# A change to a kernel

A Trainium2 kernel in raw Bass. Each change is traced through the code before it is run; then its result is given, and at the end why.

## The inputs

From the reference program:

~~~python
D_MODEL = 1024
BATCH = 1
SEQ = 256
DEPTH = 2
CHUNK = 64
PLE_DIM = 256
EPS = 1e-6
N_EVEN = (DEPTH + 1) // 2
N_ODD = DEPTH // 2
MIX_WIDTH = D_MODEL
A_HEADS = 8
A_HEAD_DIM = MIX_WIDTH // 2 // A_HEADS
A_WIDTH = A_HEADS * A_HEAD_DIM
GMLP_BLOCK = 128
B_WIDTH = MIX_WIDTH - A_WIDTH
CONV_W = 3
AB_IN = 2 * A_WIDTH + 3 * B_WIDTH
C_HEAD_DIM = 128
C_HEADS = D_MODEL // C_HEAD_DIM
C_WIDTH = C_HEADS * C_HEAD_DIM
D_FF = ((8 * D_MODEL // 3 + 127) // 128) * 128
N_EXPERTS = 8
TOP_K = 2
E_FF = 7 * D_MODEL // 2
kernel_name = "hybrid_gmlp_shortconv_hgrn2_moe_trunk"
_drawn_inputs = setup_inputs
def setup_inputs(seed: int = 0) -> dict:
    key = jax.random.key(seed)
    ks = iter(jax.random.split(key, 32))
    f32 = jnp.float32
    def nrm(shape, scale):
        return jax.random.normal(next(ks), shape, f32) * scale
    return {
        "x": nrm((BATCH, SEQ, D_MODEL), 1.0),
        "p": nrm((DEPTH, BATCH, SEQ, PLE_DIM), 1.0),
        "norm_g": 1.0 + nrm((DEPTH, 4, D_MODEL), 0.1),
        "w_in_ab": nrm((N_EVEN, D_MODEL, AB_IN), D_MODEL ** -0.5),
        "a_ln_g": 1.0 + nrm((N_EVEN, A_WIDTH), 0.1),
        "a_ln_b": nrm((N_EVEN, A_WIDTH), 0.1),
        "a_ws": nrm((N_EVEN, A_HEADS, GMLP_BLOCK, GMLP_BLOCK), GMLP_BLOCK ** -0.5),
        "a_bs": 1.0 + nrm((N_EVEN, A_HEADS, GMLP_BLOCK), 0.1),
        "b_conv": nrm((N_EVEN, CONV_W, B_WIDTH), CONV_W ** -0.5),
        "w_out_ab": nrm((N_EVEN, MIX_WIDTH, D_MODEL), MIX_WIDTH ** -0.5),
        "ffn_w_gu": nrm((N_EVEN, D_MODEL, 2 * D_FF), D_MODEL ** -0.5),
        "ffn_w_down": nrm((N_EVEN, D_FF, D_MODEL), D_FF ** -0.5),
        "w_in_c": nrm((N_ODD, D_MODEL, 4 * C_WIDTH), D_MODEL ** -0.5),
        "lb_param": nrm((DEPTH, C_WIDTH), 0.5),
        "c_onorm_g": 1.0 + nrm((N_ODD, C_WIDTH), 0.1),
        "w_out_c": nrm((N_ODD, C_WIDTH, D_MODEL), C_WIDTH ** -0.5),
        "w_router": nrm((N_ODD, D_MODEL, N_EXPERTS), D_MODEL ** -0.5),
        "b_router": nrm((N_ODD, N_EXPERTS), 0.01),
        "e_w_gu": nrm((N_ODD, N_EXPERTS, D_MODEL, 2 * E_FF), D_MODEL ** -0.5),
        "e_w_down": nrm((N_ODD, N_EXPERTS, E_FF, D_MODEL), E_FF ** -0.5),
        "ple_w_proj": nrm((DEPTH, PLE_DIM, D_MODEL), PLE_DIM ** -0.5),
        "ple_w_gate": nrm((DEPTH, D_MODEL, D_MODEL), D_MODEL ** -0.5),
    }
def setup_inputs(seed=0):
    import zlib
    import numpy as np
    out = dict(_drawn_inputs(seed))
    spreads = {}
    factors = {}
    for name, (base, spread) in spreads.items():
        noise = np.random.default_rng([zlib.crc32(name.encode()), seed]).standard_normal(out[name].shape)
        drawn = base * np.exp(spread * noise) if base else spread * noise
        out[name] = __import__('jax').numpy.asarray(drawn.astype(out[name].dtype))
    for name, factor in factors.items():
        out[name] = (out[name] * factor).astype(out[name].dtype)
    return out
~~~

## The kernel

This version passes the check below. Parts that the changes do not touch are left out, as marked.

~~~python
from contextlib import ExitStack
import concourse.bass as bass
from concourse import mybir
ALU = mybir.AluOpType
ACT = mybir.ActivationFunctionType
AXX = mybir.AxisListType.X
F32 = mybir.dt.float32
F32R = mybir.dt.float32r
BF16 = mybir.dt.bfloat16
I32 = mybir.dt.int32
U8 = mybir.dt.uint8
P = 128
RING = 6
RAW = 3
GW = 2048
HW = GW // 2
N = 512
EPS = 1e-6
V_N00, V_N02, V_N10, V_N12, V_LB0, V_LB1, V_ABS, V_CONV, V_COLS = 0, 8, 16, 24, 32, 40, 48, 56, 68
def trunk(nc, x_d, pT_d, columns_d, norm_g, w_in_ab, a_ln_g, a_ln_b, wsT_d, w_out_ab, ffn_w_gu,
          ffn_w_down, w_in_c, c_onorm_g, w_out_c, w_router, b_router, e_w_gu, e_w_down,
          ple_w_proj, ple_w_gate, out_d):
    _, SEQ, D = x_d.shape
    T = SEQ // P
    KT = D // P
    HK = KT // 2
    FF = ffn_w_down.shape[1]
    FB = FF // 256
    E = e_w_down.shape[1]
    EF = e_w_down.shape[2]
    EU = EF // N
    ITEM = 6 * EU
    XTRA = T * P * 2 // (P + 1)
    ITEMS = E + XTRA
    HEADS, HD = 8, 128
    AH, AD = wsT_d.shape[1], a_ln_g.shape[1] // wsT_d.shape[1]
    AW = AH * AD
    G_AB = 0
    G_OUT = G_AB + 2 * 5
    G_FFN = G_OUT + 4
    G_PLE0 = G_FFN + 3 * FB
    G_INC = G_PLE0 + 5
    G_OUTC = G_INC + 16
    G_MOE = G_OUTC + 4
    assert G_MOE % RING == 0 and ITEM % RING == 0 and G_MOE % RAW == 0
    with ExitStack() as ctx:
        def sb(name, shape, dt=F32):
            return ctx.enter_context(nc.sbuf_tensor(name, shape, dt))
        def sem(name):
            return ctx.enter_context(nc.semaphore(name))
        raw = sb("raw", [P, RAW, GW])
        w_hi = sb("w_hi", [P, RING, GW], F32R)
        w_lo = sb("w_lo", [P, RING, GW], F32R)
        x = sb("x", [P, T, D])
        xn = sb("xn", [P, T, D])
# ... lines 56 to 60 left out
        SC = sb("SC", [P, 9 * 1024 + 8])
        ident = sb("ident", [P, P])
        ones = sb("ones", [P, P])
        before = sb("before", [P, P])
        iota_c = sb("iota_c", [P, P])
        seg = sb("seg", [P, 7, P], U8)
        zeros = sb("zeros", [P, N], BF16)
        junk = sb("junk", [P, T * D], BF16)
        vcol = sb("vcol", [P, V_COLS])
        wr_hi = sb("wr_hi", [P, KT, E], F32R)
        wr_lo = sb("wr_lo", [P, KT, E], F32R)
        br = sb("br", [P, E])
        ss = sb("ss", [P, 8])
        nr = sb("nr", [P, 3, 16])
        lbc = sb("lbc", [P, 4, HEADS])
        rt = sb("rt", [P, 384])
        tab = sb("tab", [P, 2, T, ITEMS + 2])
        selT = sb("selT", [P, T, P], F32R)
        cur = sb("cur", [P, 2, T])
        itab = sb("itab", [1, 8], I32)
        PS = ctx.enter_context(nc.psum_tensor("PS", [P, 8, N], F32))
        def area(k, n=1):
            return SC[:, 1024 * k:1024 * (k + n)]
        wr = SC[:, 1024:1024 + KT * E].rearrange("p (k e) -> p k e", k=KT)
        av = area(0).rearrange("p (t n) -> p t n", t=T)
        xb = area(1).rearrange("p (t n) -> p t n", t=T)
        bg = area(2).rearrange("p (t n) -> p t n", t=T)
        wsT = area(4).rearrange("p (h i) -> p h i", h=AH)
        lng = SC[:, 5 * 1024:5 * 1024 + AW]
        lnb = SC[:, 5 * 1024 + AW:6 * 1024]
        vc = area(6).rearrange("p (t n) -> p t n", t=T)
        sq = area(7).rearrange("p (t n) -> p t n", t=T)
        cT = SC[:, 8 * 1024:8 * 1024 + HK * (SEQ + 2)].rearrange("p (k s) -> p k s", k=HK)
        conv = area(6).rearrange("p (k s) -> p k s", k=HK)
        ybT = area(7).rearrange("p (k s) -> p k s", k=HK)
        uu = xn[:, 0, :].rearrange("p (t n) -> p t n", t=T)
        ya = xn[:, 1, :].rearrange("p (t n) -> p t n", t=T)
        yg = (area(5).rearrange("p (c n) -> p c n", c=2), area(8).rearrange("p (c n) -> p c n", c=2))
        sg = SC[:, 3 * 1024:3 * 1024 + N]
        hh = SC[:, 3 * 1024 + N:4 * 1024]
        pT_in = SC[:, 4 * 1024 + 512:5 * 1024]
        pgate = area(6, 2).rearrange("p (t c n) -> p t c n", t=T, c=2)
        qT = area(0, 2).rearrange("p (h s) -> p h s", h=HEADS)
        kT = area(2, 2).rearrange("p (h s) -> p h s", h=HEADS)
        attn = area(4, 2).rearrange("p (h t n) -> p h t n", h=HEADS, t=T)
        attx = area(6).rearrange("p (h n) -> p h n", h=HEADS)
        iv = area(7, 2).rearrange("p (t n) -> p t n", t=T)
        f_nat = area(4, 2).rearrange("p (t n) -> p t n", t=T)
        q_nat = area(7, 2).rearrange("p (t n) -> p t n", t=T)
        fT = xn[:, :, :].rearrange("p t n -> p (t n)").rearrange("p (h s) -> p h s", h=HEADS)
        tot = area(6)
        oo = area(0, 2).rearrange("p (t n) -> p t n", t=T)
        osq = area(2, 2)
        gg = xn
        acc = area(0, 2).rearrange("p (t n) -> p t n", t=T)
        ye_hi, ye_lo = xT_hi[:, :, P:2 * P], xT_lo[:, :, P:2 * P]
        sel = SC[:, 4 * 1024:4 * 1024 + T * P].rearrange("p (t c) -> p t c", t=T)
        x_full = [sem(f"x_full{t}") for t in range(T)]
        raw_full = [(sem(f"raw_full{i}a"), sem(f"raw_full{i}b")) for i in range(RAW)]
        hi_done, lo_done, used = sem("hi_done"), sem("lo_done"), sem("used")
        gain_full, gain_free = sem("gain_full"), sem("gain_free")
        columns_full, router_full, ws_full, ln_full, p_full = (
            sem("columns_full"), sem("router_full"), sem("ws_full"), sem("ln_full"), sem("p_full"))
        consts, seg_in = sem("consts"), sem("seg_in")
        s_wsE, s_wr = sem("wsT_ready"), sem("wr_split")
        xT_psum, xT_act, xT_ready = sem("xT_psum"), sem("xT_act"), sem("xT_ready")
        xn_ready = sem("xn_ready")
        ss_ready, rstd_ready = sem("ss_ready"), sem("rstd_ready")
        y_squared, weighed = sem("y_squared"), sem("weighed")
        x_ready = sem("x_ready")
        v_gelu, vn_ready, xb_ready, c_ready, bg_ready, u_ready = (
            sem("v_gelu"), sem("vn_ready"), sem("xb_ready"), sem("c_ready"), sem("bg_ready"), sem("u_ready"))
        cT_psum, cT_ready, bgT_psum, yb_ready, gm_done, ya_ready = (
            sem("cT_psum"), sem("cT_ready"), sem("bgT_psum"), sem("yb_ready"), sem("gm_done"), sem("ya_ready"))
        yT_psum, ybT_ready, yb_act, ya_act, yaT_ready = sem("yT_psum"), sem("ybT_ready"), sem("yb_act"), sem("ya_act"), sem("yaT_ready")
        y_tile0 = sem("y_tile0")
        silu_done, h_ready, cur_step = sem("silu_done"), sem("h_ready"), sem("cur_step")
        hT_psum, hT_act, hT_ready = sem("hT_psum"), sem("hT_act"), sem("hT_ready")
        pT_act, pT_ready = sem("pT_act"), sem("pT_ready")
        gate_act = sem("gate_act")
        f_evac, q_evac, i_evac, g_evac = (
            sem("f_evac"), sem("q_evac"), sem("i_evac"), sem("g_evac"))
        fT_psum, fT_act, k_ready, qT_psum, qT_act = (
            sem("fT_psum"), sem("fT_act"), sem("k_ready"), sem("qT_psum"), sem("qT_act"))
        qk_ready, at_done = sem("qk_ready"), sem("at_done")
        o_done, o_sq, o_ready = sem("o_done"), sem("o_sq"), sem("o_ready")
        exp_ask, exp_done = sem("exp_ask"), sem("exp_done")
        lg_done, lg_max, lg_exp, sel_cnt, cnt_done, table_ready = (
            sem("lg_done"), sem("lg_max"), sem("lg_exp"), sem("sel_cnt"), sem("cnt_done"), sem("table_ready"))
        sel_ready, tsel_psum, selT_ready = sem("sel_ready"), sem("tsel_psum"), sem("selT_ready")
        gat_done, xg_act, xg_ready = sem("gathered"), sem("xg_act"), sem("xg_ready")
        ye_act, ye_ready, sc_done, acc_done = sem("ye_act"), sem("ye_ready"), sem("scattered"), sem("acc_done")
        act_step, dve_step, pool_step = sem("act_step"), sem("dve_step"), sem("pool_step")
        stored = sem("stored")
        block = ctx.enter_context(nc.Block())
        @block.sync
        def _(sp):
            def load(g, src, turns=0):
                for s in range(2):
                    part = slice(s * HW, (s + 1) * HW)
                    if g >= RAW:
                        sp.wait_ge(lo_done, turns * 2 * RING + (2 * (g - RAW) + s + 1))
                    sp.dma_start(raw[:, g % RAW, part], src[:, part]).then_inc(raw_full[g % RAW][s], 16)
            for t in range(T):
                sp.dma_start(x[:, t, :], x_d[0, t * P:(t + 1) * P, :]).then_inc(x_full[t], 16)
            sp.dma_start(vcol[:, :], columns_d).then_inc(columns_full, 16)
            g = G_AB
            for c in (1, 2, 3, 4, 0):
                for h in range(2):
                    load(g, w_in_ab[2 * c + h])
                    g += 1
            for h in (1, 0):
                for c in range(2):
                    load(g, w_out_ab[2 * c + h])
                    g += 1
            def load_gu(g, b, turns=0):
                for h in range(2):
                    load(g + h, ffn_w_gu[bass.ds(2 * b + h, 1), :, :].rearrange("g p n -> p (g n)"), turns)
            def load_down(g, b, turns=0):
                load(g, ffn_w_down[0][bass.ds(b * 256, 256), :].rearrange("(p r) n -> p (r n)", p=P), turns)
            load_gu(g, 0)
            with sp.Fori(0, (FB - 1) // 2) as it:
                for j in range(2):
                    load_gu(G_FFN + 2 + 3 * j, 2 * it + j + 1, it)
                    load_down(G_FFN + 4 + 3 * j, 2 * it + j, it)
            load_down(G_PLE0 - 1, FB - 1)
            def load_ple(layer, g, turns=0):
                load(g, ple_w_proj[layer].rearrange("(p r) n -> p (r n)", p=P), turns)
                for j in range(4):
                    load(g + 1 + j, ple_w_gate[4 * layer + j], turns)
            load_ple(0, G_PLE0)
            g = G_INC
            for c in (2, 3, 0, 1, 4, 5, 6, 7):
                for h in range(2):
                    load(g, w_in_c[2 * c + h])
                    g += 1
            for c in range(2):
                for h in range(2):
                    load(g, w_out_c[2 * c + h])
                    g += 1
            dn = e_w_down[0].rearrange("e f n -> e (f n)")
            def unit_gu(g, e, u, turns):
                for q in range(4):
                    src = e_w_gu[bass.ds(e, 1), bass.ds(u * 4 + q, 1), :, :]
                    load(g + q, src.rearrange("e g p n -> p (e g n)"), turns)
            def unit_down(g, e, u, turns):
                for j in range(2):
                    src = dn[bass.ds(e, 1), bass.ds(u * (N * D) + j * 256 * D, 256 * D)]
                    load(g + j, src.rearrange("e (p m) -> p (e m)", p=P), turns)
            def load_item(i, e, following):
                with sp.Fori(0, EU - 1) as u:
                    unit_gu(G_MOE + 4, e, u + 1, i * EU + u)
                    unit_down(G_MOE + 8, e, u, i * EU + u)
                if following is not None:
                    unit_gu(G_MOE + ITEM - 2, following, 0, i * EU)
                    unit_down(G_MOE + ITEM + 2, e, EU - 1, i * EU)
                else:
                    unit_down(G_MOE + ITEM - 2, e, EU - 1, i * EU)
            unit_gu(G_MOE, 0, 0, 0)
            with sp.Fori(0, E - 1) as i:
                load_item(i, i, i + 1)
            sp.wait_ge(table_ready, 1)
            last_item = sp.value_load(itab[0:1, 0:1], min_val=E - 1, max_val=ITEMS - 1)
            with sp.If(last_item > E - 1):
                with sp.Fori(E - 1, last_item) as i:
                    e = sp.value_load(itab[0:1, bass.ds(i - (E - 2), 1)], min_val=0, max_val=E - 1)
                    following = sp.value_load(itab[0:1, bass.ds(i - (E - 3), 1)], min_val=0, max_val=E - 1)
                    load_item(i, e, following)
            e = sp.value_load(itab[0:1, bass.ds(last_item - (E - 2), 1)], min_val=0, max_val=E - 1)
            load_item(last_item, e, None)
            load_ple(1, G_MOE, last_item * EU + EU)
            sp.wait_ge(x_ready, 6 * T)
            for t in range(T):
                sp.dma_start(out_d[0, t * P:(t + 1) * P, :], x[:, t, :]).then_inc(stored, 16)
            sp.wait_ge(stored, 16 * T)
        @block.gpsimd
        def _(pool):
            count = [0]
            def step(ins):
                count[0] += 1
                ins.then_inc(pool_step, 1)
                pool.wait_ge(pool_step, count[0])
            step(pool.memset(ident[:, :], 0.0))
            step(pool.affine_select(out=ident[:, :], in_=ident[:, :], compare_op=ALU.not_equal, fill=1.0, base=0,
                                    pattern=[[-1, P]], channel_multiplier=1))
            step(pool.memset(ones[:, :], 1.0))
            step(pool.affine_select(out=before[:, :], in_=ones[:, :], compare_op=ALU.is_gt, fill=0.0, base=0,
                                    pattern=[[1, P]], channel_multiplier=-1))
            pool.memset(zeros[:, :], 0.0).then_inc(consts, 1)
            pool.iota(iota_c[:, :].bitcast(I32), pattern=[[1, P]], base=0, channel_multiplier=0).then_inc(seg_in, 1)
            pool.iota(rt[:, 0:P].bitcast(I32), pattern=[[0, P]], base=0, channel_multiplier=1).then_inc(seg_in, 1)
            pool.wait_ge(lo_done, 2)
            pool.dma_start(wr[:, :, :], w_router).then_inc(router_full, 16)
            pool.dma_start(br[:, :], b_router[0:1, :].broadcast_to([P, E])).then_inc(router_full, 16)
            pool.dma_start(wsT, wsT_d).then_inc(ws_full, 16)
            pool.dma_start(lng, a_ln_g[0:1, :].broadcast_to([P, AW])).then_inc(ln_full, 16)
            pool.dma_start(lnb, a_ln_b[0:1, :].broadcast_to([P, AW])).then_inc(ln_full, 16)
            gains = [norm_g[0, 1:2], norm_g[0, 3:4], c_onorm_g[0:1], norm_g[1, 1:2], norm_g[1, 3:4]]
            for n, v in enumerate(gains):
                if n:
                    pool.wait_ge(gain_free, n)
                pool.dma_start(gain[:, :], v.broadcast_to([P, D])).then_inc(gain_full, 16)
                if n == 1:
                    pool.dma_start(pT_in, pT_d[0]).then_inc(p_full, 16)
                if n == 4:
                    pool.dma_start(pT_in, pT_d[1]).then_inc(p_full, 16)
        @block.tensor
        def _(pe):
            def split_matmul(out, a_hi, a_lo, b_hi, b_lo, start, stop):
                pe.matmul(out, a_hi, b_hi, start=start, stop=False, skip_group_check=True)
                pe.matmul(out, a_lo, b_hi, start=False, stop=False, skip_group_check=True)
                return pe.matmul(out, a_hi, b_lo, start=False, stop=stop, skip_group_check=True)
            banks_of = ((0, 1), (2, 3), (4, 5), (6, 7), (4, 6), (5, 7))
            OUT = 4
            def part(g, s, t, pair, h, first, last):
                for j in (2 * s, 2 * s + 1):
                    r = slice(j * N, (j + 1) * N)
                    tok = slice(t * P, (t + 1) * P)
                    m = split_matmul(PS[:, banks_of[pair][t], :], xT_hi[:, HK * h + j, tok], xT_lo[:, HK * h + j, tok],
                                     w_hi[:, g % RING, r], w_lo[:, g % RING, r],
                                     first and j == 0, last and j == HK - 1)
                return m
            def half_granule(g, pair, h, first, last, turns=0):
                for s in range(2):
                    pe.wait_ge(lo_done, turns * 2 * RING + (2 * g + s + 1))
                    for t in range(T):
                        m = part(g, s, t, pair, h, first, last)
                    m.then_inc(used, 1)
            def tile_by_tile(granules, ready, turn=(), closing=False, turns=0):
                for t in range(T):
                    if ready is not None:
                        pe.wait_ge(xT_ready, ready + t + 1)
                    for g, pair, h, first, last in granules:
                        if g == granules[-1][0] and t < len(turn):
                            turn[t]()
                        for s in range(2):
                            if t == 0:
                                pe.wait_ge(lo_done, turns * 2 * RING + (2 * g + s + 1))
                            m = part(g, s, t, pair, h, first, last)
                            if t == T - 1:
                                m.then_inc(used, 1)
                    if t == 0 and closing:
                        m.then_inc(y_tile0, 1)
            def turn_x(src, t):
                for b in range(2):
                    for j in range(HK):
                        kt = HK * b + j
                        m = pe.transpose(PS[:, 4 + 2 * t + b, j * P:(j + 1) * P], src[:, t, kt * P:(kt + 1) * P],
                                         ident[:, :])
                    m.then_inc(xT_psum, 1)
            def turn_xn(n, t):
                pe.wait_ge(xn_ready, T * n + t + 1)
                turn_x(xn, t)
# ... lines 314 to 354 left out
            def clear(banks):
                for b in banks:
                    pe.matmul(PS[:, b, :], zeros[:, 0:P], zeros[:, :], start=True, stop=False, skip_group_check=True)
            def ffn_gu(g, turns=0):
                half_granule(g, 0, 0, True, False, turns)
                half_granule(g + 1, 0, 1, False, True, turns)
            def ffn_turn(n):
                pe.wait_ge(h_ready, n)
                hv = hh.rearrange("p (t q r) -> p t r q", t=T, r=2)
                for r in range(2):
                    for t in range(T):
                        c = (r * T + t) * P
                        m = pe.transpose(PS[:, 2, c:c + P], hv[:, t, r, :], ident[:, :])
                m.then_inc(hT_psum, 1)
            def ffn_down(g, n, turns=0):
                pe.wait_ge(hT_ready, n)
                for r in range(2):
                    pe.wait_ge(lo_done, turns * 2 * RING + (2 * g + r + 1))
                    for c in range(2):
                        for t in range(T):
                            a = slice((r * T + t) * P, (r * T + t + 1) * P)
                            w = slice(r * D + c * N, r * D + (c + 1) * N)
                            m = split_matmul(PS[:, 4 + 2 * t + c, :], hT_hi[:, a], hT_lo[:, a],
                                             w_hi[:, g % RING, w], w_lo[:, g % RING, w], False, False)
                    m.then_inc(used, 1)
            def ffn_last(g, n):
                pe.wait_ge(hT_ready, n)
                pe.wait_ge(lo_done, 2 * g + 2)
                for t in range(T):
                    for r in range(2):
# ... lines 385 to 403 left out
            def ple(layer, g, turned, following, turns=0):
# ... lines 405 to 407 left out
                for kk in range(2):
                    pe.wait_ge(lo_done, turns * 2 * RING + (2 * g + kk + 1))
                    for c in range(2):
                        for t in range(T):
# ... lines 412 to 416 left out
                def turn(t):
                    pe.wait_ge(x_ready, turned + t + 1)
                    turn_x(x, t)
                turn(0)
# ... lines 421 to 423 left out
            def proj(n, evac=None):
                c, h = n // 2, n % 2
                if evac:
                    pe.wait_ge(*evac)
                half_granule(G_INC + n, c % 2, h, h == 0, h == 1)
            def turn_heads(src, signal):
                for hd in range(HEADS):
                    for t in range(T):
                        c = (hd % 2) * SEQ + t * P
                        m = pe.transpose(PS[:, 4 + hd // 2, c:c + P], src[:, t, hd * P:(hd + 1) * P], ident[:, :])
                    if hd % 2:
                        m.then_inc(signal, 1)
            def level(n):
                pe.wait_ge(qk_ready, n + 1)
                for hd in range(HEADS):
                    for t in range(T):
                        tok = slice(t * P, (t + 1) * P)
                        c = (hd % 2) * SEQ + t * P
                        m = pe.matmul(PS[:, 4 + hd // 2, c:c + P], kT[:, hd, tok], qT[:, hd, tok],
                                      start=True, stop=True, skip_group_check=True)
                m.then_inc(at_done, 1)
# ... lines 445 to 487 left out
            def turn_o(t):
                pe.wait_ge(o_ready, t + 1)
                turn_x(oo, t)
            turn_o(0)
# ... lines 492 to 511 left out
            def gather(half):
                for k in range(HK * half, HK * (half + 1)):
                    for t in range(T):
                        m = pe.matmul(PS[:, 6 + half, (k % 4) * P:(k % 4 + 1) * P], xn[:, t, k * P:(k + 1) * P],
                                      sel[:, t, :], start=(t == 0), stop=(t == T - 1), skip_group_check=True)
                m.then_inc(gat_done, 1)
            def turn_sel():
                for t in range(T):
                    m = pe.transpose(PS[:, 3, t * P:(t + 1) * P], sel[:, t, :], ident[:, :])
                m.then_inc(tsel_psum, 1)
            def scatter():
                for t in range(T):
                    for c in range(2):
                        o, q = PS[:, 4 - 4 * t + c, :], slice(HK * c, HK * (c + 1))
                        pe.matmul(o, selT[:, t, :], ye_hi[:, q, :], start=True, stop=False, skip_group_check=True)
                        m = pe.matmul(o, selT[:, t, :], ye_lo[:, q, :], start=False, stop=True, skip_group_check=True)
                    m.then_inc(sc_done, 1)
            def unit_gu(g, turns):
                for side in range(2):
                    for h in range(2):
                        for j in range(HK):
                            if j % 2 == 0:
                                pe.wait_ge(lo_done, turns * 2 * RING + (2 * (g + 2 * side + h) + j // 2 + 1))
                            r = slice(j * N, (j + 1) * N)
                            s = (g + 2 * side + h) % RING
                            m = split_matmul(PS[:, side, :], xT_hi[:, HK * h + j, 0:P], xT_lo[:, HK * h + j, 0:P],
                                             w_hi[:, s, r], w_lo[:, s, r], h == 0 and j == 0, h == 1 and j == HK - 1)
                            if j % 2:
                                m.then_inc(used, 1)
            def unit_turn(n):
                pe.wait_ge(h_ready, n)
                hv = hh.rearrange("p (j q r) -> p j r q", j=2, r=2)
                for j in range(2):
                    for r in range(2):
                        c = (j * 2 + r) * P
                        m = pe.transpose(PS[:, 2, c:c + P], hv[:, j, r, :], ident[:, :])
                m.then_inc(hT_psum, 1)
            def unit_down(g, n, last, turns):
                pe.wait_ge(hT_ready, n)
                for j in range(2):
                    for r in range(2):
                        pe.wait_ge(lo_done, turns * 2 * RING + (2 * (g + j) + r + 1))
                        for c in range(2):
                            a = slice((j * 2 + r) * P, (j * 2 + r + 1) * P)
                            w = slice(r * D + c * N, r * D + (c + 1) * N)
                            s = (g + j) % RING
                            m = split_matmul(PS[:, 4 + c, :], hT_hi[:, a], hT_lo[:, a],
                                             w_hi[:, s, w], w_lo[:, s, w], False, last and j == 1 and r == 1)
                        m.then_inc(used, 1)
            def item(i, last):
# ... lines 562 to 574 left out
                with pe.Fori(0, EU - 1) as u:
                    unit_gu(G_MOE + 4, i * EU + u)
                    unit_down(G_MOE + 8, i * EU + u + (FB + 1), False, i * EU + u)
                    unit_turn(i * EU + u + (FB + 2))
                if last:
                    unit_down(G_MOE + ITEM - 2, i * EU + (FB + EU), True, i * EU)
                else:
                    pe.wait_ge(selT_ready, i + 2)
                    turn_sel()
                    pe.wait_ge(xg_ready, i + 2)
                    unit_gu(G_MOE + ITEM - 2, i * EU)
                    unit_down(G_MOE + ITEM + 2, i * EU + (FB + EU), True, i * EU)
            pe.wait_ge(sel_ready, 1)
            gather(0)
            gather(1)
            turn_sel()
            pe.wait_ge(table_ready, 1)
            last_item = pe.value_load(itab[0:1, 0:1], min_val=E - 1, max_val=ITEMS - 1)
            pe.wait_ge(xg_ready, 1)
            unit_gu(G_MOE, 0)
            with pe.Fori(0, last_item) as i:
                item(i, False)
            item(last_item, True)
            pe.wait_ge(ye_ready, last_item + 2)
            pe.wait_ge(selT_ready, last_item + 2)
            scatter()
            ple(1, G_MOE, 4 * T, [], last_item * EU + EU)
        @block.scalar
        def _(act):
            def hi(g, turns=0):
                for s in range(2):
                    part = slice(s * HW, (s + 1) * HW)
                    if g >= RING:
                        act.wait_ge(used, turns * 2 * RING + (2 * (g - RING) + s + 1))
                    act.wait_ge(raw_full[g % RAW][s], turns * (16 * RING // RAW) + 16 * (g // RAW + 1))
                    act.activation(w_hi[:, g % RING, part], raw[:, g % RAW, part], ACT.Copy).then_inc(hi_done, 1)
            def product(g, turns=0):
                act.wait_ge(used, turns * 2 * RING + 2 * g)
            def his(a, b):
                for g in range(a, b):
                    hi(g)
            def xT(t, n, v):
                for b in range(2):
                    act.wait_ge(xT_psum, 2 * T * n + 2 * t + b + 1)
                    for j in range(HK):
                        kt, src = HK * b + j, PS[:, 4 + 2 * t + b, j * P:(j + 1) * P]
                        m = act.activation(xT_hi[:, kt, t * P:(t + 1) * P], src, ACT.Copy,
                                           scale=1.0 if v is None else vcol[:, v + kt:v + kt + 1])
                    m.then_inc(xT_act, 1)
            def square_y(k, t, src):
                for c in range(2):
                    if c == 1:
                        act.wait_ge(weighed, 2 * T * k + 2 * t + 1)
                    act.activation(junk[:, t * D + c * N:t * D + (c + 1) * N], src(t)[:, c, :], ACT.Square,
                                   accum_out=ss[:, 2 * c + t:2 * c + t + 1]).then_inc(y_squared, 1)
            def square_x(t):
                act.activation(junk[:, t * D:(t + 1) * D], x[:, t, :], ACT.Square,
                               accum_out=ss[:, 4 + t:5 + t]).then_inc(ss_ready, 1)
            def scale_x(t, n):
                act.wait_ge(rstd_ready, T * n + t + 1)
                act.activation(xn[:, t, :], x[:, t, :], ACT.Copy, scale=nr[:, 1, t:t + 1]).then_inc(xn_ready, 1)
            in_psum = lambda t: PS[:, 4 + 2 * t:6 + 2 * t, :]
            def norms(k, y_n, g, x_n, n, v, turned, between=lambda: None):
                for t in range(T):
                    if t == 0:
                        act.wait_ge(y_tile0, y_n)
                    else:
                        between()
                        product(g)
                    square_y(k, t, in_psum)
                    act.wait_ge(x_ready, x_n + t + 1)
                    square_x(t)
                    scale_x(t, n)
                    xT(t, turned, v)
# ... lines 649 to 659 left out
            act.wait_ge(router_full, 32)
            act.activation(wr_hi[:, :, :], wr[:, :, :], ACT.Copy).then_inc(s_wr, 1)
            act.wait_ge(exp_ask, 1)
            act.activation(lbc[:, 0:2, :], lbc[:, 2:4, :], ACT.Exp).then_inc(exp_done, 1)
# ... lines 664 to 667 left out
            product(G_AB + 4)
            act.activation(xb, PS[:, 2:4, :], ACT.Copy).then_inc(xb_ready, 1)
            his(9, 12)
            product(G_AB + 8)
            act.activation(bg, PS[:, 6:8, :], ACT.Copy).then_inc(bg_ready, 1)
            act.wait_ge(cT_psum, 1)
            act.activation(cT[:, :, 2:SEQ + 2], PS[:, 2:4, :].rearrange("p b (k s) -> p (b k) s", k=2),
                           ACT.Copy).then_inc(cT_ready, 1)
            his(12, 14)
            product(G_AB + 10)
            act.activation(uu, PS[:, 0:2, :], ACT.Gelu_apprx_tanh).then_inc(u_ready, 1)
            act.wait_ge(ybT_ready, 1)
            act.activation(xT_hi[:, HK:KT, :], ybT, ACT.Copy).then_inc(yb_act, 1)
            act.wait_ge(yT_psum, 1)
            act.activation(xT_hi[:, 0:HK, :], PS[:, 2:4, :].rearrange("p b (k s) -> p (b k) s", k=2),
                           ACT.Copy).then_inc(ya_act, 1)
            his(14, 18)
            norms(0, 1, G_FFN, 0, 1, V_N02, 1)
            his(18, 20)
            def silu():
                act.activation(sg.rearrange("p (t n) -> p t n", t=T), PS[:, 0:2, 0:256], ACT.Silu).then_inc(silu_done, 1)
            def hT(n):
                act.wait_ge(hT_psum, n)
                act.activation(hT_hi[:, :], PS[:, 2, :], ACT.Copy).then_inc(hT_act, 1)
            hi(20)
            product(G_FFN + 2)
# ... lines 694 to 707 left out
            def pT(n):
                act.wait_ge(p_full, 16 * n)
                act.activation(hT_hi[:, :], pT_in, ACT.Copy).then_inc(pT_act, 1)
            def gate(t):
                for c in range(2):
                    act.activation(pgate[:, t, c, :], PS[:, 4 + 2 * t + c, :], ACT.Sigmoid).then_inc(gate_act, 1)
# ... lines 714 to 719 left out
            for t in range(T):
# ... lines 721 to 723 left out
                gate(t)
                act.wait_ge(x_ready, 2 * T + t + 1)
                square_x(t)
                scale_x(t, 2)
                xT(t, 3, V_N10)
            his(56, 59)
            product(G_INC + 2)
            act.activation(f_nat[:, :, 0:N], PS[:, 0:2, :], ACT.Copy).then_inc(f_evac, 1)
            his(59, 61)
            product(G_INC + 4)
            act.activation(f_nat[:, :, N:D], PS[:, 2:4, :], ACT.Copy).then_inc(f_evac, 1)
            his(61, 62)
            product(G_INC + 6)
            act.activation(q_nat[:, :, 0:N], PS[:, 0:2, :], ACT.Copy).then_inc(q_evac, 1)
            for b in range(4):
                act.wait_ge(fT_psum, b + 1)
# ... lines 740 to 742 left out
            product(G_INC + 8)
            act.activation(q_nat[:, :, N:D], PS[:, 2:4, :], ACT.Copy).then_inc(q_evac, 1)
            for b in range(4):
                act.wait_ge(qT_psum, b + 1)
# ... lines 747 to 749 left out
            product(G_INC + 10)
            act.activation(iv[:, :, 0:N], PS[:, 0:2, :], ACT.Copy).then_inc(i_evac, 1)
            his(66, 68)
            product(G_INC + 12)
            act.activation(iv[:, :, N:D], PS[:, 2:4, :], ACT.Copy).then_inc(i_evac, 1)
            his(68, 70)
            product(G_INC + 14)
# ... lines 757 to 770 left out
            def xg(n):
                act.wait_ge(gat_done, n * 2)
                for k in range(KT):
                    m = act.activation(xT_hi[:, k, 0:P], PS[:, 6 + k // 4, (k % 4) * P:(k % 4 + 1) * P], ACT.Copy,
                                       scale=vcol[:, V_N12 + k:V_N12 + k + 1])
                m.then_inc(xg_act, 1)
            def unit_silu():
                act.activation(sg, PS[:, 0, :], ACT.Silu).then_inc(silu_done, 1)
            act.wait_ge(table_ready, 1)
            last_item = act.value_load(itab[0:1, 0:1], min_val=E - 1, max_val=ITEMS - 1)
            def output(g, turns):
                product(g, turns)
                act.activation(ye_hi, PS[:, 4:6, :].rearrange("p b (k c) -> p (b k) c", k=HK), ACT.Copy).then_inc(ye_act, 1)
            def item(i, last):
                product(G_MOE + 2, i * EU)
# ... lines 786 to 793 left out
                act.activation(selT[:, :, :], PS[:, 3, 0:T * P].rearrange("p (t c) -> p t c", t=T),
                               ACT.Copy).then_inc(selT_ready, 1)
                def unit(u, end):
                    for q in (10, 11, 12):
                        hi(G_MOE + q, i * EU + u)
                    product(G_MOE + 8, i * EU + u)
                    unit_silu()
                    if end:
                        xg(i + 2)
                    hi(G_MOE + 13, i * EU + u)
                    hi(G_MOE + 14, i * EU + u)
                    hT(i * EU + u + (FB + 2))
                    hi(G_MOE + 15, i * EU + u)
                with act.Fori(0, EU - 2) as u:
                    unit(u, False)
                unit(EU - 2, not last)
                for q in ((4,) if last else (4, 5, 6)):
                    hi(G_MOE + ITEM + q, i * EU)
            xg(1)
            for q in (4, 5, 6):
                hi(G_MOE + q)
            product(G_MOE + 4)
            with act.Fori(0, last_item) as i:
                item(i, False)
            item(last_item, True)
            output(G_MOE, last_item * EU + EU)
            pT(2)
            act.wait_ge(acc_done, last_item * T + 3 * T)
            for t in range(T):
                square_y(3, t, lambda t: acc[:, t, :].rearrange("p (c n) -> p c n", c=2))
            xT(0, 6, None)
            xT(1, 6, None)
            act.wait_ge(y_tile0, 5)
            gate(0)
            product(G_MOE + 5, last_item * EU + EU)
            gate(1)
        @block.vector
        def _(dve):
            count = [0]
            def step(ins):
                count[0] += 1
                ins.then_inc(dve_step, 1)
                dve.wait_ge(dve_step, count[0])
            def lo(g, turns=0):
                for s in range(2):
                    part = slice(s * HW, (s + 1) * HW)
                    dve.wait_ge(hi_done, turns * 2 * RING + (2 * g + s + 1))
                    dve.tensor_tensor(w_lo[:, g % RING, part], raw[:, g % RAW, part], w_hi[:, g % RING, part].bitcast(F32),
                                      ALU.subtract).then_inc(lo_done, 1)
            def los(a, b):
                for g in range(a, b):
                    lo(g)
            def rsqrt(c0, c1):
                v, y, a = (nr[:, k, c0:c1] for k in range(3))
                step(dve.tensor_single_scalar(a.bitcast(I32), v.bitcast(I32), 1, op=ALU.logical_shift_right))
                step(dve.tensor_scalar(y.bitcast(I32), a.bitcast(I32), -1.0, float(0x5F3759DF), ALU.mult, ALU.add))
                for _ in range(3):
                    step(dve.tensor_tensor(a, y, y, ALU.mult))
                    step(dve.scalar_tensor_tensor(out=a, in0=a, scalar=-0.5, in1=v, op0=ALU.mult, op1=ALU.mult))
                    step(dve.scalar_tensor_tensor(out=y, in0=a, scalar=1.5, in1=y, op0=ALU.add, op1=ALU.mult))
            def norm_x(n, t):
                dve.wait_ge(ss_ready, T * n + t + 1)
                step(dve.tensor_scalar(nr[:, 0, t:t + 1], ss[:, 4 + t:5 + t], 1.0 / D, EPS, ALU.mult, ALU.add))
                rsqrt(t, t + 1)
                dve.sem_inc(rstd_ready, 1)
            def weigh_y(k, t, gains, src):
                dve.wait_ge(gain_full, 16 * gains)
                for c in (1, 0):
                    if c == 0:
                        dve.wait_ge(y_squared, 2 * T * k + 2 * t + 1)
                    dve.tensor_tensor(yg[t][:, c, :], src(t)[:, c, :], gain[:, c * N:(c + 1) * N], ALU.mult).then_inc(weighed, 1)
                dve.wait_ge(weighed, 2 * T * k + 2 * t + 2)
                if t == T - 1 and gains < 5:
                    dve.sem_inc(gain_free, 1)
            def stats_y(k, t):
                dve.wait_ge(y_squared, 2 * T * k + 2 * t + 2)
                step(dve.tensor_tensor(nr[:, 2, t:t + 1], ss[:, t:t + 1], ss[:, T + t:T + t + 1], ALU.add))
                step(dve.tensor_scalar(nr[:, 0, t:t + 1], nr[:, 2, t:t + 1], 1.0 / D, EPS, ALU.mult, ALU.add))
                rsqrt(t, t + 1)
            def add_y(t, xr):
                xt = x[:, t, :].rearrange("p (c n) -> p c n", c=2)
                dve.scalar_tensor_tensor(out=xt, in0=yg[t], scalar=nr[:, 1, t:t + 1], in1=xt, op0=ALU.mult,
                                         op1=ALU.add).then_inc(x_ready, 1)
                dve.wait_ge(x_ready, xr + t + 1)
            def xT(t, n, v):
                for b in range(2):
                    dve.wait_ge(xT_act, 2 * T * n + 2 * t + b + 1)
                    for j in range(HK):
                        kt, src = HK * b + j, PS[:, 4 + 2 * t + b, j * P:(j + 1) * P]
                        dst, up = xT_lo[:, kt, t * P:(t + 1) * P], xT_hi[:, kt, t * P:(t + 1) * P].bitcast(F32)
                        if v is None:
                            m = dve.tensor_tensor(dst, src, up, ALU.subtract)
                        else:
                            m = dve.scalar_tensor_tensor(out=dst, in0=src, scalar=vcol[:, v + kt:v + kt + 1],
                                                         in1=up, op0=ALU.mult, op1=ALU.subtract)
                m.then_inc(xT_ready, 1)
            in_psum = lambda t: PS[:, 4 + 2 * t:6 + 2 * t, :]
            def norms(k, y_n, g, gains, n, xr, v, turned, between=lambda: None):
                for t in range(T):
                    if t == 0:
                        dve.wait_ge(y_tile0, y_n)
                    else:
                        between()
                        dve.wait_ge(used, 2 * g)
                    weigh_y(k, t, gains, in_psum)
                    stats_y(k, t)
                    add_y(t, xr)
                    norm_x(n, t)
                    xT(t, turned, v)
# ... lines 903 to 940 left out
            AG = T * AH
# ... lines 942 to 991 left out
            def hidden(n):
                dve.wait_ge(silu_done, n)
                dve.tensor_tensor(hh.rearrange("p (t n) -> p t n", t=T), sg.rearrange("p (t n) -> p t n", t=T),
                                  PS[:, 0:2, 256:512], ALU.mult).then_inc(h_ready, 1)
            def hT(n):
                dve.wait_ge(hT_act, n)
                dve.tensor_tensor(hT_lo[:, :], PS[:, 2, :], hT_hi[:, :].bitcast(F32), ALU.subtract).then_inc(hT_ready, 1)
# ... lines 999 to 1007 left out
            def pT(n):
                dve.wait_ge(pT_act, n)
                dve.tensor_tensor(hT_lo[:, :], pT_in, hT_hi[:, :].bitcast(F32), ALU.subtract).then_inc(pT_ready, 1)
            def embed(n, t, xr):
                for c in range(2):
                    g = pgate[:, t, c, :]
                    dve.wait_ge(gate_act, 2 * T * n + 2 * t + c + 1)
                    step(dve.tensor_tensor(g, g, PS[:, 2 * c + t, :], ALU.mult))
                dve.tensor_tensor(x[:, t, :].rearrange("p (c n) -> p c n", c=2), x[:, t, :].rearrange("p (c n) -> p c n", c=2),
                                  pgate[:, t, :, :], ALU.add).then_inc(x_ready, 1)
                dve.wait_ge(x_ready, xr + t + 1)
            dve.wait_ge(y_tile0, 2)
            weigh_y(1, 0, 2, in_psum)
# ... lines 1021 to 1047 left out
            def meet(lv):
                at = attn.rearrange("p h t n -> p (h t) n")
                src = PS[:, 4:8, :].rearrange("p b (g n) -> p (b g) n", g=4)
                dve.wait_ge(at_done, lv + 1)
                if lv == 0:
                    step(dve.tensor_tensor(at, src, ident[:, :].unsqueeze(1).broadcast_to([P, 2 * HEADS, P]), ALU.mult))
                else:
                    step(dve.copy_predicated(at, seg[:, lv - 1, :].unsqueeze(1).broadcast_to([P, 2 * HEADS, P]), src))
# ... lines 1056 to 1086 left out
            for t in range(T):
# ... lines 1088 to 1094 left out
                step(dve.tensor_tensor(ot, PS[:, 2 * t:2 * t + 2, :].rearrange("p b (h n) -> p (b h) n", n=HD),
                                       nr[:, 1, heads].unsqueeze(2).broadcast_to([P, HEADS, HD]), ALU.mult))
                dve.tensor_tensor(oo[:, t, :], oo[:, t, :], gg[:, t, :], ALU.mult).then_inc(o_ready, 1)
                dve.wait_ge(o_ready, t + 1)
                xT(t, 4, None)
            norms(2, 4, G_MOE, 4, 3, 3 * T, V_N12, 5, lambda: los(74, 76))
# ... lines 1101 to 1105 left out
            def by_row(v):
                return v.unsqueeze(2).broadcast_to([P, E, E])
            def by_col(v):
                return v.unsqueeze(1).broadcast_to([P, E, E])
# ... lines 1110 to 1143 left out
            def select(col):
                dve.tensor_copy(cur[:, 0, :].unsqueeze(2), tab[:, 0, :, bass.ds(col, 1)]).then_inc(cur_step, 1)
            def compare():
                for t in range(T):
                    m = dve.tensor_scalar(sel[:, t, :], iota_c[:, :], cur[:, 0, t:t + 1], None, ALU.is_equal)
                m.then_inc(sel_ready, 1)
# ... lines 1150 to 1176 left out
            def xg(n):
                dve.wait_ge(xg_act, n)
                for k in range(KT):
                    m = dve.scalar_tensor_tensor(out=xT_lo[:, k, 0:P], in0=PS[:, 6 + k // 4, (k % 4) * P:(k % 4 + 1) * P],
                                                 scalar=vcol[:, V_N12 + k:V_N12 + k + 1],
                                                 in1=xT_hi[:, k, 0:P].bitcast(F32), op0=ALU.mult, op1=ALU.subtract)
                m.then_inc(xg_ready, 1)
            def unit_hidden(n):
                dve.wait_ge(silu_done, n)
                dve.tensor_tensor(hh, sg, PS[:, 1, :], ALU.mult).then_inc(h_ready, 1)
            def output(n):
                dve.wait_ge(ye_act, n)
                dve.tensor_tensor(ye_lo, PS[:, 4:6, :].rearrange("p b (k c) -> p (b k) c", k=HK), ye_hi.bitcast(F32),
                                  ALU.subtract).then_inc(ye_ready, 1)
            def add_output(i, steps):
                dve.tensor_copy(cur[:, 1, :].unsqueeze(2), tab[:, 1, :, bass.ds(i, 1)]).then_inc(cur_step, 1)
                dve.wait_ge(cur_step, steps)
                dve.wait_ge(acc_done, i * T + T)
                for t in range(T):
                    dve.wait_ge(sc_done, i * T + (t + 1))
                    b = 4 - 4 * t
                    dve.scalar_tensor_tensor(out=acc[:, t, :], in0=PS[:, b:b + 2, :].rearrange("p b n -> p (b n)"),
                                             scalar=cur[:, 1, t:t + 1], in1=acc[:, t, :], op0=ALU.mult,
                                             op1=ALU.add).then_inc(acc_done, 1)
# ... lines 1201 to 1208 left out
                def unit(u, end):
                    for q in (10, 11, 12):
                        lo(G_MOE + q, i * EU + u)
                    unit_hidden(i * EU + u + (FB + 2))
                    if end:
                        xg(i + 2)
                    lo(G_MOE + 13, i * EU + u)
                    lo(G_MOE + 14, i * EU + u)
                    hT(i * EU + u + (FB + 2))
                    lo(G_MOE + 15, i * EU + u)
# ... lines 1219 to 1245 left out
_INS = ["x", "p", "norm_g", "w_in_ab", "a_ln_g", "a_ln_b", "a_ws", "a_bs", "b_conv", "w_out_ab", "ffn_w_gu",
        "ffn_w_down", "w_in_c", "lb_param", "c_onorm_g", "w_out_c", "w_router", "b_router", "e_w_gu", "e_w_down",
        "ple_w_proj", "ple_w_gate"]
_LAID_OUT = ["x", "pT", "columns", "norm_g", "w_in_ab", "a_ln_g", "a_ln_b", "a_wsT", "w_out_ab", "ffn_w_gu",
             "ffn_w_down", "w_in_c", "c_onorm_g", "w_out_c", "w_router", "b_router", "e_w_gu", "e_w_down",
             "ple_w_proj", "ple_w_gate"]
def granules(w, sides=1, columns=512):
    n, rows, m = w.shape
    w = w.reshape(n, 2, 4, P, sides, m // sides // columns, columns)
    w = w.transpose(0, 5, 1, 3, 2, 4, 6)
    return w.reshape(n, 2 * m // sides // columns, P, 4 * sides * columns)
def expert_granules(w):
    n, rows, m = w.shape
    w = w.reshape(n, 2, 4, P, 2, m // 1024, 512)
    w = w.transpose(0, 5, 4, 1, 3, 2, 6)
    return w.reshape(n, 4 * (m // 1024), P, GW)
def kernel(**inputs):
# ... lines 1263 to 1278 left out
    for name in _LAID_OUT:
        a = _np.ascontiguousarray(data[name])
        arrays[f"in_{name}"] = a
        args.append(nc.dram_tensor(f"in_{name}", a.shape, _mybir.dt.from_np(a.dtype), kind="ExternalInput").ap())
    out = nc.dram_tensor("out_0", inputs["x"].shape, _mybir.dt.float32, kind="ExternalOutput").ap()
# ... lines 1284 to 1287 left out
~~~

## The check

Each version is built for the chip and then run in the instruction-level simulator with its race detector on. The run must end, and the outputs must be finite and agree with the reference within bounds. A version can fail by a data race, a semaphore race, a deadlock, NaN or inf, wrong values, a read of memory that it has not written, or a refusal by the build. The simulator fills memory that was never written with NaN and refuses most reads of bytes that still belong to an earlier tile.

## Change 1, to the kernel above

~~~diff
--- before.py
+++ after.py
@@ -96,8 +96,8 @@
         uu = xn[:, 0, :].rearrange("p (t n) -> p t n", t=T)
         ya = xn[:, 1, :].rearrange("p (t n) -> p t n", t=T)
         yg = (area(5).rearrange("p (c n) -> p c n", c=2), area(8).rearrange("p (c n) -> p c n", c=2))
-        sg = SC[:, 3 * 1024:3 * 1024 + N]
-        hh = SC[:, 3 * 1024 + N:4 * 1024]
+        sg = junk[:, :].bitcast(F32)[:, 0:N]
+        hh = junk[:, :].bitcast(F32)[:, N:2 * N]
         pT_in = SC[:, 4 * 1024 + 512:5 * 1024]
         pgate = area(6, 2).rearrange("p (t c n) -> p t c n", t=T, c=2)
         qT = area(0, 2).rearrange("p (h s) -> p h s", h=HEADS)
@@ -116,7 +116,7 @@
         ye_hi, ye_lo = xT_hi[:, :, P:2 * P], xT_lo[:, :, P:2 * P]
         sel = SC[:, 4 * 1024:4 * 1024 + T * P].rearrange("p (t c) -> p t c", t=T)
         x_full = [sem(f"x_full{t}") for t in range(T)]
-        raw_full = [(sem(f"raw_full{i}a"), sem(f"raw_full{i}b")) for i in range(RAW)]
+        raw_full = [(sem(f"raw_full{i}a"), sem(f"raw_full{i}b")) for i in range(RING)]
         hi_done, lo_done, used = sem("hi_done"), sem("lo_done"), sem("used")
         gain_full, gain_free = sem("gain_full"), sem("gain_free")
         columns_full, router_full, ws_full, ln_full, p_full = (
@@ -152,15 +152,26 @@
         ye_act, ye_ready, sc_done, acc_done = sem("ye_act"), sem("ye_ready"), sem("scattered"), sem("acc_done")
         act_step, dve_step, pool_step = sem("act_step"), sem("dve_step"), sem("pool_step")
         stored = sem("stored")
+        more_raw = [area(k, 2) for k in (2, 5, 7)]
+        def raw_slot(g):
+            return g % RAW if g < G_MOE else g % RING
+        def raw_part(g, s):
+            k = raw_slot(g)
+            return raw[:, k, s * HW:(s + 1) * HW] if k < RAW else more_raw[k - RAW][:, s * HW:(s + 1) * HW]
+        def raw_count(g, turns):
+            if g < G_MOE:
+                return turns * (16 * RING // RAW) + 16 * (g // RAW + 1)
+            return turns * 16 + 16 * ((g - G_MOE) // RING + 1 + (G_MOE // RAW if g % RING < RAW else 0))
         block = ctx.enter_context(nc.Block())
         @block.sync
         def _(sp):
-            def load(g, src, turns=0):
+            def load(g, src, turns=0, first=False):
+                back = RAW if g < G_MOE or first else RING
                 for s in range(2):
                     part = slice(s * HW, (s + 1) * HW)
                     if g >= RAW:
-                        sp.wait_ge(lo_done, turns * 2 * RING + (2 * (g - RAW) + s + 1))
-                    sp.dma_start(raw[:, g % RAW, part], src[:, part]).then_inc(raw_full[g % RAW][s], 16)
+                        sp.wait_ge(lo_done, turns * 2 * RING + (2 * (g - back) + s + 1))
+                    sp.dma_start(raw_part(g, s), src[:, part]).then_inc(raw_full[raw_slot(g)][s], 16)
             for t in range(T):
                 sp.dma_start(x[:, t, :], x_d[0, t * P:(t + 1) * P, :]).then_inc(x_full[t], 16)
             sp.dma_start(vcol[:, :], columns_d).then_inc(columns_full, 16)
@@ -199,10 +210,12 @@
                     load(g, w_out_c[2 * c + h])
                     g += 1
             dn = e_w_down[0].rearrange("e f n -> e (f n)")
-            def unit_gu(g, e, u, turns):
+            def unit_gu(g, e, u, turns, first=False):
                 for q in range(4):
+                    if first and q == RAW:
+                        sp.wait_ge(o_ready, T)
                     src = e_w_gu[bass.ds(e, 1), bass.ds(u * 4 + q, 1), :, :]
-                    load(g + q, src.rearrange("e g p n -> p (e g n)"), turns)
+                    load(g + q, src.rearrange("e g p n -> p (e g n)"), turns, first and q < RAW)
             def unit_down(g, e, u, turns):
                 for j in range(2):
                     src = dn[bass.ds(e, 1), bass.ds(u * (N * D) + j * 256 * D, 256 * D)]
@@ -216,7 +229,8 @@
                     unit_down(G_MOE + ITEM + 2, e, EU - 1, i * EU)
                 else:
                     unit_down(G_MOE + ITEM - 2, e, EU - 1, i * EU)
-            unit_gu(G_MOE, 0, 0, 0)
+            unit_gu(G_MOE, 0, 0, 0, True)
+            sp.wait_ge(x_ready, 4 * T)
             with sp.Fori(0, E - 1) as i:
                 load_item(i, i, i + 1)
             sp.wait_ge(table_ready, 1)
@@ -606,8 +620,8 @@
                     part = slice(s * HW, (s + 1) * HW)
                     if g >= RING:
                         act.wait_ge(used, turns * 2 * RING + (2 * (g - RING) + s + 1))
-                    act.wait_ge(raw_full[g % RAW][s], turns * (16 * RING // RAW) + 16 * (g // RAW + 1))
-                    act.activation(w_hi[:, g % RING, part], raw[:, g % RAW, part], ACT.Copy).then_inc(hi_done, 1)
+                    act.wait_ge(raw_full[raw_slot(g)][s], raw_count(g, turns))
+                    act.activation(w_hi[:, g % RING, part], raw_part(g, s), ACT.Copy).then_inc(hi_done, 1)
             def product(g, turns=0):
                 act.wait_ge(used, turns * 2 * RING + 2 * g)
             def his(a, b):
@@ -838,7 +852,7 @@
                 for s in range(2):
                     part = slice(s * HW, (s + 1) * HW)
                     dve.wait_ge(hi_done, turns * 2 * RING + (2 * g + s + 1))
-                    dve.tensor_tensor(w_lo[:, g % RING, part], raw[:, g % RAW, part], w_hi[:, g % RING, part].bitcast(F32),
+                    dve.tensor_tensor(w_lo[:, g % RING, part], raw_part(g, s), w_hi[:, g % RING, part].bitcast(F32),
                                       ALU.subtract).then_inc(lo_done, 1)
             def los(a, b):
                 for g in range(a, b):
~~~

### Trace

1. Hunks in order.
 - `sg`, `hh` move from area 3 of `SC` to fp32 views of `junk`.
 - `raw_full` grows from 3 to 6 semaphore pairs.
 - `more_raw`, `raw_slot`, `raw_part`, `raw_count` are new; slots 3, 4, 5 lie on areas 2-3, 5-6, 7-8 of `SC`.
 - `load` gets `first` and a distance `back`.
 - `unit_gu` on SP waits `o_ready` T before q = 3.
 - SP waits `x_ready` 4T after the first `unit_gu`.
 - ACT `hi` and DVE `lo` address through `raw_part`; `hi` waits `raw_count`.

2. Constants. T = 2, KT = 8, FB = 11, EU = 7, ITEM = 42, E = 8, ITEMS = 11. G_FFN = 14, G_PLE0 = 47, G_INC = 52, G_OUTC = 68, G_MOE = 72. The real granule is g + 6·turns, and 72 is a multiple of 6, so `g % RING` is stable over turns.

3. Size and form of the `junk` views. `junk` is [P, 2048] bf16, 4096 bytes per partition. As F32 it has 1024 columns: `sg` takes 0:512, `hh` 512:1024. Both fit exactly, at 4-byte offsets. They stay fp32 SBUF operands for ACT, DVE and the PE transpose. `bitcast` between element widths is not used elsewhere in the printed code; the slice taken after it needs the last dim halved, its ordinary meaning. No new SBUF is allocated. The semaphores number somewhat over a hundred, below the 256 on the core of the Trainium skill's overview page, of which some are reserved.

4. Can squares into `junk` collide with `sg` or `hh`? Before the FFN, `square_x(1)` writes bf16 columns 1024:2048, the bytes of `hh`. It signals `ss_ready`, DVE answers `rstd_ready`, and ACT waits on that in `scale_x`. The first `silu` and `hidden(1)` come later, the latter behind `silu_done`. After the FFN, ACT's `hT(n)` waits `hT_psum`, raised by the transposes that read `hh`, themselves behind `h_ready`, which follows the read of `sg`. The next `square_y` stands behind that and behind `y_tile0`. In MoE the same chain holds with `unit_silu`, and `square_y(3, ...)` follows `act.wait_ge(acc_done, last_item * T + 3 * T)`. Closed on both ends. Within the loops the reuse of `sg` and `hh` is ordered by the same semaphores, whatever bytes they name.

5. Semaphore counts for `hi`. Granules 0..71 put 24 increments of 16 on each half of slots 0..2.
 - g = 72: 16·(0+1+24) = 400 = 384 + 16.
 - g = 75: slot 3, 16·1 = 16, its first.
 - g = 78, turns 0: 16·(1+1+24) = 416, second MoE load of slot 0.
 - g = 82, u = 0: slot 4, 32, after 76 and 82. With u = 3: granule 100, 80; occupants 76, 82, 88, 94, 100 are five.
 - G_MOE+ITEM+4 = 118: 46//6+1 = 8, giving 128; occupants 76 to 118 are eight.
 - At i = 7 the turns add 49·16, seven per item. These agree.
For g < 72, with the FFN loop, `turns * 32` is unchanged.

6. Can two loads of one slot be in flight under one semaphore? A later load waits `lo_done` of the previous occupant. For 72, 73, 74 the previous occupants are 69, 70, 71; `first and q < RAW` makes `back` 3, so the right ones are awaited. For 78 the occupant is 72 and `back` is 6. For 76 the wait names granule 70, which is harmless since slot 4 is fresh. `lo` follows `hi_done`, so both readers are finished. No early fill.

7. Slot 3, granule 75, lands on areas 2-3. Who uses them last? `kT`, `bg`, `osq`; `sg` and `hh` have left. The statistics from `osq` feed `nr`, which scales `ot`, before `dve.tensor_tensor(oo...).then_inc(o_ready, 1)`. `o_ready` 2 is reached only after the second tile. `kT` is read by PE in `level`, long before `o_done`. The lines that write and read `osq` are left out; the increment of `o_ready`, on a DVE instruction behind the one that sums `osq`, carries the order. `oo` and `acc` keep areas 0-1, outside the slot.

8. Slots 4 and 5, areas 5-8. Last users before MoE are `attn`, `attx`, `iv`, then `yg` (areas 5 and 8) in `norms(2, 4, G_MOE, 4, 3, 3 * T, ...)`. There `add_y(t, 3T)` reads `yg[t]` and raises `x_ready` to 7 and 8. SP's `sp.wait_ge(x_ready, 4 * T)` waits 8 before granule 76. Both reads are complete. Earlier increments are 2 (first norm), 2 (FFN norm), 2 (embed; ACT waits 2T+t+1), so 8 cannot come early. `sel` (area 4, first 256) and `pT_in` (area 4, second half) lie outside every slot.

9. Does the new SP stop deadlock? Before `o_ready` 2 all granules to 71 and 72..74 are issued. DVE's `los(74, 76)` stands between the two tiles of norms(2), before `x_ready` 8, and needs granule 75. That one waits only on `o_ready` 2 and lo of 69, both met before norms(2). Granule 76 is first converted by `for q in (4, 5, 6): hi(G_MOE + q)` after `xg(1)`, past `x_ready` 8. No cycle.

10. End of MoE: `load_ple(1, G_MOE, ...)` uses granules 72..76 at turn last·7+7, that is slots 0..4. Slot 4 covers area 5, which is `yg[0]`, and area 6, part of `pgate`. Could the last norm write `yg[0]` while the weights wait there? ACT converts that granule in `item(last_item, True)`: `for q in ((4,) if last else (4, 5, 6)): hi(G_MOE + ITEM + q, i * EU)`, ahead of `output` and the squares. It waits `raw_full`, so the DMA has landed. DVE's matching `lo` and its `weigh_y(3, ...)` are in left-out lines 1219-1245; the printed DVE `unit` mirrors ACT's one for one, but the tail's order is not printed. Slot 5 gets no ple granule, so area 8 is free once granule ITEM-1 is converted.

11. `pgate` at the end: ACT `gate(0)` follows `y_tile0` 5, which PE raises after the first tile passed its `lo_done` waits on all closing granules, 76 included. Areas 6-7 are therefore drained. The first `pgate` use, in layer 0, precedes slots 4 and 5 altogether.

12. The changed `lo` reads SBUF fp32 from partition 0 in both inputs, as needed for VectorE; the DMA targets are contiguous 1024-column halves of `SC`, inside its 9224 columns (slot 5 ends at 9216).

13. Weighing. Counts, distances and reuse waits agree in first, middle and last trips. The riskiest access is the DMA into areas 5-8, over `yg`, closed by `sp.wait_ge(x_ready, 4 * T)`; the residual doubt is the unseen DVE tail around `yg[0]`. The forecast is a pass.

Verdict before the run: it passes the check (chance of passing: 86 in 100).

### Result

The version passed the check.

## Why change 1 passed

A near version deadlocked:

~~~text
DeadlockException: Deadlock detected!
simulate(): machine quiescent with 43 timeline(s) still parked — deadlock:
  core 0 I-1171: parked on SemWait { wait: SyncWait { sync_type: semaphore, id: 118, ant_name: Some("gain_free"), wait_mode: sem_ge_imm, wait_value: Some(4), wait_reg: None }, receive_overhead_ns: 8 }
  core 0 I-2873: parked on SemWait { wait: SyncWait { sync_type: semaphore, id: 131, ant_name: Some("xn_ready"), wait_mode: sem_ge_imm, wait_value: Some(8), wait_reg: None }, receive_overhead_ns: 29 }
~~~

From that version to this one:

~~~diff
--- before.py
+++ after.py
@@ -214,5 +214,5 @@
                 for q in range(4):
                     if first and q == RAW:
-                        sp.wait_ge(x_ready, 4 * T)
+                        sp.wait_ge(o_ready, T)
                     src = e_w_gu[bass.ds(e, 1), bass.ds(u * 4 + q, 1), :, :]
                     load(g + q, src.rearrange("e g p n -> p (e g n)"), turns, first and q < RAW)
@@ -231,4 +231,5 @@
                     unit_down(G_MOE + ITEM - 2, e, EU - 1, i * EU)
             unit_gu(G_MOE, 0, 0, 0, True)
+            sp.wait_ge(x_ready, 4 * T)
             with sp.Fori(0, E - 1) as i:
                 load_item(i, i, i + 1)
~~~

The fragile place is granule 75, the first load of slot 3. DVE converts it in `los(74, 76)`, which `norms(2, 4, G_MOE, 4, 3, 3 * T, ...)` runs between its two tiles, before `add_y` of tile 1 raises `x_ready` to 8. SP must therefore issue that load before `x_ready` reaches 8. `sp.wait_ge(o_ready, T)` allows it: slot 3 lies on areas 2-3, which no printed line uses once `oo` is finished (the lines that write and read `osq` are left out). Only granule 76 onward, whose slots cover areas 5-8 and so `yg`, stands behind `sp.wait_ge(x_ready, 4 * T)`.

The near version put that `x_ready` wait in front of granule 75. SP then waits for 8, DVE waits for `hi_done` of 75, ACT for the load, and 8 never comes. The message fits. `gain_free` 4 is raised in `weigh_y` of tile 1, after the `los`. `xn_ready` 8 is T·3 + 1 + 1, raised by `scale_x` of tile 1 in the same norm. Those two are downstream waits; the SP and DVE entries are likely among the unprinted ones of the 43.

The deciding rule comes from the code: a queue's wait must not depend on work that needs a load issued later on that same queue.

The trace in hindsight. The forecast was right, and step 9 decided it: it placed `los(74, 76)` before `x_ready` 8 and found that 75 needs only `o_ready` 2 and the earlier lo counts. One aside is off: step 3 puts the semaphores somewhat over a hundred, while the printed declarations come to exactly 100 (T = 2, six pairs in `raw_full`).

Recounted: 400 for granule 72, 80 for granule 100, 128 for granule 118, and a slot 5 end of 9216 all hold. Steps 7 and 10 rested on left-out lines (the writes and reads of `osq`, the DVE tail around `yg[0]`), and step 4 on the printed uses of `junk`. The pass settles these for the simulated run, as it does the legality of the widening `bitcast` in step 3; a run on a chip is not run.

To carry over. When prefetch buffers take over scratch memory, check for each first load both that its wait covers the last user of those bytes, and that the event awaited does not itself need that load, for instance through a conversion placed between two tiles of a norm.
